# A change to a kernel

A Trainium2 kernel in raw Bass for eight cores. Each change is traced through the code before it is run; then its result is given, and at the end why.

## The inputs

From the reference program:

~~~python
D_MODEL = 2048
BATCH = 8
SEQ = 2048
DEPTH = 1
N_META = 16
POOL_WIDTH = D_MODEL // 2
POOL_WINDOWS = (2, 4, 8, 16)
N_POOL_GROUPS = len(POOL_WINDOWS)
POOL_GROUP_DIM = POOL_WIDTH // N_POOL_GROUPS
CONV_WIDTH = D_MODEL // 2
CONV_KERNEL = 31
D_FF = 4 * D_MODEL
IN_COLS = POOL_WIDTH + 2 * CONV_WIDTH + 2 * D_MODEL
RMS_EPS = 1e-6
LN_EPS = 1e-5
def setup_inputs(seed: int = 0) -> dict:
    key = jax.random.key(seed)
    ks = jax.random.split(key, 24)
    f32 = jnp.float32
    n = lambda k, shape, s: jax.random.normal(k, shape, f32) * s
    gain = lambda k, shape: 1.0 + 0.05 * jax.random.normal(k, shape, f32)
    return {
        "x": jax.random.normal(ks[0], (BATCH, SEQ, D_MODEL), f32),
        "meta": n(ks[1], (N_META, D_MODEL), 1.0),
        "g_pre_mix": gain(ks[2], (DEPTH, D_MODEL)),
        "w_in": n(ks[3], (DEPTH, D_MODEL, IN_COLS), D_MODEL ** -0.5),
        "w_pool_grp": n(ks[4], (DEPTH, N_POOL_GROUPS, POOL_GROUP_DIM, POOL_GROUP_DIM), POOL_GROUP_DIM ** -0.5),
        "pool_scale": gain(ks[5], (DEPTH, POOL_WIDTH)),
        "w_pool_out": n(ks[6], (DEPTH, POOL_WIDTH, D_MODEL), POOL_WIDTH ** -0.5),
        "w_dw": n(ks[7], (DEPTH, CONV_KERNEL, CONV_WIDTH), CONV_KERNEL ** -0.5),
        "b_dw": n(ks[8], (DEPTH, CONV_WIDTH), 0.02),
        "conv_ln_g": gain(ks[9], (DEPTH, CONV_WIDTH)),
        "conv_ln_b": n(ks[10], (DEPTH, CONV_WIDTH), 0.02),
        "w_conv_out": n(ks[11], (DEPTH, CONV_WIDTH, D_MODEL), CONV_WIDTH ** -0.5),
        "w_o": n(ks[12], (DEPTH, D_MODEL, D_MODEL), D_MODEL ** -0.5),
        "g_post_mix": gain(ks[13], (DEPTH, D_MODEL)),
        "g_pre_mlp": gain(ks[14], (DEPTH, D_MODEL)),
        "w_up": n(ks[15], (DEPTH, D_MODEL, D_FF), D_MODEL ** -0.5),
        "w_down": n(ks[16], (DEPTH, D_FF, D_MODEL), D_FF ** -0.5),
        "g_post_mlp": gain(ks[17], (DEPTH, D_MODEL)),
    }
~~~

## The kernel

This version passes the check below. Parts that the changes do not touch are left out, as marked.

~~~python
import contextlib
import numpy as np
import concourse.bass as bass
import concourse.mybir as mybir
from concourse.bass_utils import run_bass_kernel_spmd
F32 = mybir.dt.float32
BF16 = mybir.dt.bfloat16
AF = mybir.ActivationFunctionType
ALU = mybir.AluOpType
AX = mybir.AxisListType
D = 2048
SEQ = 2048
NMETA = 16
CW = 1024
KCONV = 31
TP = 1024
NPASS = SEQ // TP
RMS_EPS = 1e-6
# ... lines 19 to 30 left out
    def up(self, sem, *step):
        n = self.now.get(sem, 0) + 1
        self.now[sem] = n
        assert self.value.setdefault((sem,) + step, n) == n, (sem, step)
        return 1
    def at(self, sem, *step):
        if self.strict:
            return self.value[(sem,) + step]
        return self.value.get((sem,) + step, 1)
class Dry:
    def then_inc(self, sem, n):
        return self
    def wait_ge(self, sem, n):
        return self
# ... lines 45 to 48 left out
def build_program():
    nc = bass.Bass("TRN2", target_bir_lowering=False, dynamic_dma_scratch_size=DMA_SCRATCH)
    def din(name, shape):
        return nc.dram_tensor(name, list(shape), F32, kind="ExternalInput").ap()
    x_d = din("x", [16, 128, SEQ])
# ... lines 54 to 63 left out
    h_d = nc.dram_tensor("h_keep", [16, 128, SEQ], F32, kind="Internal").ap()
# ... lines 65 to 72 left out
        at = ptr[0]
# ... lines 74 to 76 left out
    wdw = cst[:, 0:248]
    gpm, gpl, gqm, gql = (cst[:, 248 + 16 * i:264 + 16 * i] for i in range(4))
    psc, bdw, lng, lnb = (cst[:, 312 + 8 * i:320 + 8 * i] for i in range(4))
# ... lines 80 to 83 left out
    wgrp = sb(room(4096), [128, 4, 2, 256], BF16, "wgrp")
# ... lines 85 to 93 left out
    U = sb(U0, [128, 2, 16, 512], BF16, "u")
    F = sb(F0, [128, 2, 16, 512], F32, "f")
# ... lines 96 to 98 left out
    hid = sb(H0, [128, 16, TP], BF16, "hid")
    cc = sb(H0, [128, 8, TP], F32, "cc")
    pB = [[sb(H0 + 4096 * j + 2048 * h, [128, 512], BF16, f"pB{j}_{h}") for j in range(8)] for h in range(2)]
    hsq = sb(H0, [128, 8, 512], F32, "hsq")
    vst = sb(H0 + 16384, [128, 2, TP], F32, "vst")
    sgst = sb(H0 + 24576, [128, 2, TP], F32, "sgst")
    aa = sb(A0, [128, 8, 1056], BF16, "aa")
    pA = sb(P0, [128, 8, TP], BF16, "pA")
    def piece(i, name):
        return sb(S0 + 2048 * i, [128, 512], F32, name)
# ... lines 109 to 120 left out
    i_r = [r_o, piece(7, "ri1")]
    xsq0 = [accY, accH]
    metaT = sb(S0 + 2048, [128, 16, 16], F32, "metaT")
    msq = sb(S0 + 3072, [128, 16, 16], F32, "msq")
# ... lines 125 to 127 left out
    mss = sb(S0 + 1536, [128, 16], F32, "mss")
    mrt = sb(S0 + 1600, [128, 16], F32, "mrt")
# ... lines 130 to 140 stand in the diff
    users = [[] for _ in range(8)]
    def add_tile(name, src, slot):
        i = len(tiles)
        tile_no[name] = i
        tiles.append(src)
# ... lines 146 to 150 left out
    for s in range(NPASS):
        ahead = [((kind, s, t), w_in_d[IN_AT[kind] + t]) for kind, t in FRONT]
# ... lines 153 to 157 left out
        for i, (name, src) in enumerate(ahead):
# ... lines 159 to 163 left out
        for i, (name, src) in enumerate(back):
# ... lines 165 to 169 left out
    def cols(s, h):
        return slice(s * TP + h * 512, s * TP + h * 512 + 512)
# ... lines 172 to 175 left out
    LAST = NPASS - 1
    T = Counts()
    BK = {}
    with contextlib.ExitStack() as es:
        def semaphore(name):
            return es.enter_context(nc.semaphore("s_" + name))
        mm_done, act_done, dve_done = semaphore("mm_done"), semaphore("act_done"), semaphore("dve_done")
        tile_in = [semaphore(f"tile{i}") for i in range(8)]
        x0_in = [semaphore(f"x0_{i}") for i in range(8)]
        x1_in = [semaphore(f"x1_{i}") for i in range(4)]
# ... lines 186 to 191 stand in the diff
        cst_in, meta_in, wgrp_in = (semaphore(n) for n in ("cst_in", "meta_in", "wgrp_in"))
# ... lines 193 to 203 stand in the diff
            def take(i, step, by):
                if freed[i] is not None:
# ... lines 206 to 210 left out
            def next_bank(step, by):
                i = ring[0] % 6
                ring[0] += 1
                return take(i, step, by)
            def arrive(name):
                i = tile_no[name]
                e.wait_ge(tile_in[slot_of[i]], 16 * slot_use[i])
                return slots[slot_of[i]]
            def leave(name):
                T.value[("mm", "tile", tile_no[name])] = T.now["mm"]
            def group(step, by, w, n, c0, nk, rhs, pace=None, cols_n=512):
                bk = next_bank(step, by)
                for k in range(nk):
                    if pace is not None:
                        pace(k)
                    inst = e.matmul(bk[:, 0:cols_n], lhsT=w[:, k * n + c0:k * n + c0 + 128], rhs=rhs(k), start=(k == 0),
                                    stop=(k == nk - 1))
                inst.then_inc(mm_done, T.up("mm", *step))
            def raw_tile(kind, h, w):
# ... lines 230 to 237 stand in the diff
                        if k == 15:
                            inst.then_inc(mm_done, T.up("mm", *steps[oc]))
            def meta_group(kind, j, w, c0, i):
                step = ("m" + kind, j)
                bk = take(6 + i, step, "act")
                for k in range(16):
                    inst = e.matmul(bk[:, 0:16], lhsT=w[:, k * 256 + c0:k * 256 + c0 + 128], rhs=uTm[:, k, :],
                                    start=(k == 0), stop=(k == 15))
                inst.then_inc(mm_done, T.up("mm", *step))
# ... lines 247 to 256 left out
            def in_tile(kind, s, t, w, halves):
                for h in halves:
                    for oc in range(2):
                        group((kind, s, 2 * t + oc, h), "act", w, 256, oc * 128, 16, lambda k: U[:, h, k, :], u_pace(s, h))
            def in_tile_pairs(kind, s, t, w):
                for oc in range(2):
                    for h in range(2):
                        group((kind, s, 2 * t + oc, h), "act", w, 256, oc * 128, 16, lambda k: U[:, h, k, :], u_pace(s, h))
# ... lines 265 to 268 left out
            for s in range(NPASS):
                if s == 0:
# ... lines 271 to 280 left out
                    for (kind, t), w in zip(RAW, held):
                        raw_tile(kind, 1, w)
                        if kind == "g":
                            e.wait_ge(dve_done, T.at("dve", "a0", 1, 15))
                            ones_sum(("N1", 0, 1), accH, "act")
                    e.wait_ge(dve_done, T.at("dve", "uTm"))
                    for (kind, t), w in zip(RAW, held):
# ... lines 288 to 300 stand in the diff
                    leave((kind, s, t))
                    if s > 0 and (kind, t) == ("v", 0):
                        e.wait_ge(dve_done, T.at("dve", "af", s - 1, 1, 15))
# ... lines 304 to 323 stand in the diff
                        e.wait_ge(act_done, T.at("act", "grp", s, 7, 1))
                    for j in (2 * pr, 2 * pr + 1):
                        group(("ya", s, h, j), "dve", w, 512, (j % 4) * 128, 8, lambda k: pA[:, k, h * 512:(h + 1) * 512])
                    if pr % 2 == 1:
                        leave(("po", s, h, pr // 2))
# ... lines 329 to 402 left out
                for g, (h, c0, n) in enumerate(groups(s)):
                    for t in range(8):
# ... lines 405 to 412 left out
                        if t == 0 and g > 0:
                            h0, d0, n0 = groups(s)[g - 1]
# ... lines 415 to 417 left out
            h, c0, n = groups(LAST)[last]
            e.wait_ge(dve_done, T.at("dve", "af", LAST, last, 15))
            ones_sum(("NF", LAST, last), (accY, accH)[h][:, c0:c0 + n], "act", 6, n)
        def scalar(e):
            def root(step, dst, n=512, bias=eps[:, 0:1]):
# ... lines 423 to 448 stand in the diff
                bk = bank_of(kind, s, j, h)
                half = slice(h * 512, (h + 1) * 512)
                if kind == "v":
                    if j >= 2:
                        e.wait_ge(dve_done, T.at("dve", "glu", s, j - 2))
                    e.activation(out=vst[:, j % 2, half], in_=bk, func=AF.Copy).then_inc(
                        act_done, T.up("act", "v", s, j, h))
                elif kind == "g":
                    if j >= 2:
                        e.wait_ge(dve_done, T.at("dve", "glu", s, j - 2))
                    e.activation(out=sgst[:, j % 2, half], in_=bk, func=AF.Sigmoid).then_inc(
                        act_done, T.up("act", "g", s, j, h))
                elif kind == "z":
                    if j >= 4:
                        e.wait_ge(dve_done, T.at("dve", "zkeep", s, j - 4))
                    elif s == 0:
                        e.wait_ge(dve_done, T.at("dve", "u", 0, 0, 15))
                    else:
                        e.wait_ge(out_kept[0], 64 * s)
# ... lines 468 to 477 stand in the diff
                e.wait_ge(mm_done, T.at("mm", "m" + kind, j))
                bk = bank_of("m" + kind, j)
                if kind == "v":
                    e.activation(out=vm[:, j, :], in_=bk[:, 0:16], func=AF.Copy).then_inc(act_done, T.up("act", "mv", j))
                elif kind == "g":
                    e.activation(out=sgm[:, j, :], in_=bk[:, 0:16], func=AF.Sigmoid).then_inc(
                        act_done, T.up("act", "mg", j))
                else:
                    e.activation(out=halo_z[:, j, :], in_=bk[:, 1:16], func=AF.Copy).then_inc(
                        act_done, T.up("act", "mz", j))
# ... lines 488 to 495 left out
            def ln_root(s, h):
                e.wait_ge(dve_done, T.at("dve", "lnq", s, h))
                e.activation(out=acq, in_=acq, func=AF.Sqrt, bias=eps[:, 1:2]).then_inc(act_done, T.up("act", "lnsd", s, h))
            def ln_silu(s, h, j):
                e.wait_ge(dve_done, T.at("dve", "lnscale", s, h, j))
                e.activation(out=pB[h][j], in_=cc[:, j, h * 512:(h + 1) * 512], func=AF.Silu, scale=lng[:, j:j + 1],
                             bias=lnb[:, j:j + 1]).then_inc(act_done, T.up("act", "pB", s, h, j))
            n_hq = 0
            for s in range(NPASS):
                if s == 0:
# ... lines 506 to 509 left out
                            e.activation(out=sgst[:, j, half], in_=sgst[:, j, half], func=AF.Sigmoid).then_inc(
                                act_done, T.up("act", "g", 0, j, h))
# ... lines 512 to 550 stand in the diff
                    if oc == 0:
                        e.wait_ge(dve_done, T.at("dve", "m", s, h, 15))
                    bk = bank_of("y", s, h, oc)
                    e.activation(out=F[:, h, oc, :], in_=bk, func=AF.Copy).then_inc(act_done, T.up("act", "yc", s, h, oc))
                    e.activation(out=bk, in_=bk, func=AF.Square).then_inc(act_done, T.up("act", "yq", s, h, oc))
# ... lines 556 to 567 left out
                def relu(q, jj, h, n):
                    e.wait_ge(mm_done, T.at("mm", "up", s, q, jj, h))
                    if n >= NRS:
                        e.wait_ge(dve_done, T.at("dve", "rs", s, n - NRS))
                    e.activation(out=rs[n % NRS], in_=bank_of("up", s, q, jj, h), func=AF.Relu).then_inc(
                        act_done, T.up("act", "up", s, q, jj, h))
# ... lines 574 to 580 stand in the diff
                    ln_silu(s, 1, j)
                root(("NO", s, 0), r_o)
# ... lines 583 to 615 left out
                for q in range(1, 4):
                    for jj in range(16):
# ... lines 618 to 620 left out
                        if q == 1 and jj == 1:
                            for h in range(2):
                                e.wait_ge(mm_done, T.at("mm", "NH", s, h))
                                e.activation(out=e4[h], in_=bank_of("NH", s, h), func=AF.Square,
                                             scale=4.0 * RMS_EPS ** 0.5 / D, bias=eps[:, 2:3]).then_inc(
                                    act_done, T.up("act", "NH", s, h))
                        if q == 2 and jj == 1 and s + 1 < NPASS:
                            root(("N1", s + 1, 0), n_r[0])
                            root(("N1", s + 1, 1), n_r[1])
# ... lines 630 to 636 stand in the diff
                            e.activation(out=banks[7], in_=rowX[r % 3], func=AF.Square).then_inc(
                                act_done, T.up("act", "q1", s + 1, h, k))
                for g, (h, c0, w) in enumerate(groups(s)):
                    for oc in range(16):
                        part = F[:, h, oc, c0:c0 + w]
# ... lines 642 to 651 left out
            h, c0, w = groups(LAST)[last]
            root(("NF", LAST, last), e4[h][:, c0:c0 + w], w, bias=0.0)
        def vector(e):
            def add(out, a, b, *step):
                return e.tensor_tensor(out=out, in0=a, in1=b, op=ALU.add).then_inc(dve_done, T.up("dve", *step))
# ... lines 657 to 661 left out
            e.memset(eps[:, 0:1], RMS_EPS)
            e.memset(eps[:, 1:2], LN_EPS)
# ... lines 664 to 673 stand in the diff
                acc = xsq0[h]
                e.wait_ge(act_done, T.at("act", "q0", h, k))
                if k > 1:
                    e.wait_ge(dve_done, T.at("dve", "a0", h, k - 1))
                add(acc, acc, hsq[:, (h * 16 + k) % 8, :], "a0", h, k)
            def scaled(h, k):
                if k == 0:
                    e.wait_ge(mm_done, T.at("mm", "z", 0, 1, h))
                e.scalar_tensor_tensor(out=U[:, h, k, :], in0=F[:, h, k, :], scalar=gpm[:, k:k + 1], in1=i_r[h],
                                       op0=ALU.mult, op1=ALU.mult).then_inc(dve_done, T.up("dve", "u", 0, h, k))
            def raw_evict(kind, h):
                half = slice(h * 512, (h + 1) * 512)
# ... lines 686 to 692 stand in the diff
                    e.tensor_tensor(out=out, in0=bank_of(kind, 0, j, h), in1=i_r[h], op=ALU.mult).then_inc(
                        dve_done, T.up("dve", kind, 0, j, h))
# ... lines 695 to 728 stand in the diff
            for k in range(16):
                scaled(1, k)
            raw_evict("z", 1)
            def tail(s, h, k):
                if k < 16:
# ... lines 734 to 743 stand in the diff
                e.wait_ge(act_done, T.at("act", "fg", LAST, g, 4 * i + 3))
                e.tensor_tensor(out=part, in0=part, in1=e4[h][:, c0:c0 + w].unsqueeze(1).broadcast_to([128, 4, w]),
                                op=ALU.mult).then_inc(dve_done, T.up("dve", "fr", LAST, g, i))
                if c0 == 0:
# ... lines 748 to 750 left out
            for s in range(NPASS):
# ... lines 752 to 755 left out
                def glu(j):
# ... lines 757 to 771 left out
                    if s + 1 < NPASS:
                        e.wait_ge(dve_done, T.at("dve", "ahalo", s, j))
                        e.tensor_copy(out=halo_a[:, j, :], in_=aa[:, j, 1024:1054]).then_inc(
                            dve_done, T.up("dve", "akeep", s, j))
                def tap(j, k, c0, n):
# ... lines 777 to 790 stand in the diff
                    for k in range(k0, k1):
# ... lines 792 to 799 stand in the diff
                        e.wait_ge(dve_done, T.at("dve", "z", s, j, 1))
# ... lines 801 to 806 left out
                    src = z
                    for i in range(j // 2 + 1):
# ... lines 809 to 811 left out
                        src = pt[i % 2]
# ... lines 813 to 816 left out
                def sum_c(h, j):
                    half = slice(h * 512, (h + 1) * 512)
                    e.wait_ge(dve_done, T.at("dve", "tap", s, j, h, KCONV - 1))
                    if j > 1:
                        e.wait_ge(dve_done, T.at("dve", "acs", s, h, j - 1))
                    add(acs, cc[:, 0, half] if j == 1 else acs, cc[:, j, half], "acs", s, h, j)
                def sum_q(h, j):
                    e.wait_ge(act_done, T.at("act", "csq", s, h, j))
                    if j > 1:
                        e.wait_ge(dve_done, T.at("dve", "acq", s, h, j - 1))
                    add(acq, acq, csq[j % 2], "acq", s, h, j)
# ... lines 828 to 890 left out
                def square_hid(q, jj, h, n):
                    e.wait_ge(act_done, T.at("act", "up", s, q, jj, h))
                    e.tensor_tensor(out=hid[:, jj, h * 512:(h + 1) * 512], in0=rs[n % NRS], in1=rs[n % NRS],
                                    op=ALU.mult).then_inc(dve_done, T.up("dve", "hid", s, q, jj, h))
# ... lines 895 to 922 stand in the diff
                sum_q(0, 5)
                sum_c(0, 6)
# ... lines 925 to 957 stand in the diff
                gate_a(1, 0)
# ... lines 959 to 993 left out
                for q in range(1, 4):
# ... lines 995 to 1001 left out
                    if q < 3:
                        for oc in range(16):
                            for h in range(2):
# ... lines 1005 to 1007 left out
                                if q == 1 and s + 1 < NPASS:
                                    i = oc * 2 + h
                                    hh, k = i // 16, i % 16
# ... lines 1011 to 1017 left out
                def f_sum(g, oc):
                    h, c0, w = groups(s)[g]
                    acc = (accY, accH)[h][:, c0:c0 + w]
                    e.wait_ge(act_done, T.at("act", "fq", s, g, oc))
                    if oc > 0:
                        e.wait_ge(dve_done, T.at("dve", "af", s, g, oc - 1))
                    add(acc, bank_of("dn3", s, g, oc)[:, 0:w], e4[h][:, c0:c0 + w] if oc == 0 else acc, "af", s, g, oc)
# ... lines 1025 to 1033 stand in the diff
                    for oc in range(17):
                        if oc < 16:
                            part = F[:, h, oc, c0:c0 + w]
                            e.wait_ge(mm_done, T.at("mm", "dn3", s, g, oc))
# ... lines 1038 to 1054 left out
            h, c0, w = groups(LAST)[last]
            inverse(e4[h][:, c0:c0 + w], "NF", LAST, last)
            for i in range(4):
                last_tail(last, i)
# ... lines 1059 to 1069 stand in the diff
                    e.wait_ge(mm_done, T.at("mm", "tile", slot_before[i]))
                if i in after_conv:
                    for j in (4, 5, 6, 7):
                        e.wait_ge(dve_done, T.at("dve", "tap", after_conv[i], j, 1, KCONV - 1))
                if i in after_pool:
                    e.wait_ge(mm_done, T.at("mm", "ya", after_pool[i], 1, 15))
                e.dma_start(out=slots[slot_of[i]], in_=src).then_inc(tile_in[slot_of[i]], 16)
        def sync(e):
            e.dma_start(out=cst, in_=cst_d).then_inc(cst_in, 16)
            for g in range(8):
# ... lines 1080 to 1085 stand in the diff
            def keep_out(s, h, g):
# ... lines 1087 to 1104 stand in the diff
                    if k >= 8:
                        e.wait_ge(dve_done, T.at("dve", "h", s, 0, k - 8))
# ... lines 1107 to 1133 stand in the diff
            e.wait_ge(mm_done, T.at("mm", "up", LAST, 3, 15, 1))
            def last_rows(h, i):
                e.dma_start(out=rowU[:, 4 * i:4 * i + 4, :],
                            in_=h_d[4 * i:4 * i + 4].rearrange("k p t -> p k t")[:, :, cols(LAST, h)]).then_inc(
# ... lines 1138 to 1199 left out
~~~

## The check

Each version is built for the chip and then run in the instruction-level simulator with its race detector on. The run must end, and the outputs must be finite and agree with the reference within bounds. A version can fail by a data race, a semaphore race, a deadlock, NaN or inf, wrong values, a read of memory that it has not written, or a refusal by the build. The simulator fills memory that was never written with NaN and refuses most reads of bytes that still belong to an earlier tile.

## Change 1, to the kernel above

~~~diff
--- before.py
+++ after.py
@@ -130,11 +130,13 @@
     rowA = [cc[:, i, 0:512] for i in range(8)]
     rowB = [sb(H0 + 16384 + 2048 * i, [128, 512], F32, f"rowB{i}") for i in range(8)]
     rowX = [piece(2 + i, f"rowX{i}") for i in range(3)]
+    rowV = [piece(2 + i, f"rowV{i}") for i in range(6)]
     rowU = sb(U0, [128, 16, 512], F32, "rowU")
     banks = [nc.alloc_psum_tensor(f"pb{i}", [128, 512], F32).ap() for i in range(8)]
-    GATES = [(kind, t) for t in range(8) for kind in ("ga", "gb")]
-    FRONT = [("v", 0), ("g", 0), ("z", 0), ("z", 1), ("v", 1), ("g", 1), ("z", 2), ("z", 3), ("v", 2), ("g", 2),
-             ("v", 3), ("g", 3)] + GATES
+    GATES = [(kind, t) for t in range(8) for kind in ("ga", "gb") if (kind, t) != ("gb", 1)]
+    FRONT = [("v", 0), ("g", 0), ("z", 0), ("z", 1), ("gb", 1), ("v", 1), ("g", 1), ("z", 2), ("z", 3), ("v", 2),
+             ("g", 2), ("v", 3), ("g", 3)] + GATES
+    FULL, LATE = (0, 1, 2, 3, 4, 5), (6, 7)
     IN_AT = {"z": 0, "v": 4, "g": 8, "ga": 12, "gb": 20}
     RAW = FRONT[:3]
     tiles, tile_no, slot_of, slot_use, slot_before = [], {}, [], [], []
@@ -186,6 +188,7 @@
         rowA_in = [semaphore(f"rowA{i}") for i in range(8)]
         rowB_in = [semaphore(f"rowB{i}") for i in range(8)]
         rowX_in = [semaphore(f"rowX{i}") for i in range(3)]
+        rowV_in = [semaphore(f"rowV{i}") for i in range(6)]
         rowU_in = [semaphore(f"rowU{i}") for i in range(4)]
         h_kept = [semaphore(f"h_kept{i}") for i in range(2)]
         out_kept = [semaphore(f"out_kept{i}") for i in range(2)]
@@ -193,11 +196,10 @@
         block = es.enter_context(nc.Block())
         def bank_of(*step):
             return banks[BK.get(step, 0)]
-        def rowX_no(kind, s, h, k):
-            per_pass = 64 + 32
-            at = {"X": 0, "U": 32, "H": 64}[kind]
-            assert s < LAST or kind != "H"
-            return (s - 1 if kind != "H" else s) * per_pass + at + h * 16 + k
+        def rowX_no(s, h, k):
+            return (s - 1) * 32 + h * 16 + k
+        def rowV_no(kind, s, h, k):
+            return ((s - 1) * 64 if kind == "U" else s * 64 + 32) + h * 16 + k
         def tensor(e):
             ring = [0]
             freed = [None] * 8
@@ -230,8 +232,10 @@
                 steps = [(kind, 0, oc, h) for oc in range(2)]
                 bks = [next_bank(step, "dve") for step in steps]
                 for k in range(16):
-                    if kind == "v":
+                    if kind == "v" and h == 0:
                         e.wait_ge(dve_done, T.at("dve", "ux", h, k))
+                    elif kind == "v":
+                        e.wait_ge(act_done, T.at("act", "ux", h, k))
                     for oc in range(2):
                         inst = e.matmul(bks[oc], lhsT=w[:, k * 256 + oc * 128:k * 256 + oc * 128 + 128], rhs=U[:, h, k, :],
                                         start=(k == 0), stop=(k == 15))
@@ -288,13 +292,31 @@
                         for oc in range(2):
                             meta_group(kind, oc, w, oc * 128, oc)
                         leave((kind, 0, t))
-                n_gate = 0
-                for kind, t in FRONT[3 if s == 0 else 0:]:
+                    pair = [(kind, t, arrive((kind, 0, t))) for kind, t in FRONT[3:5]]
+                    for h in range(2):
+                        for kind, t, w in pair:
+                            in_tile(kind, 0, t, w, (h,))
+                    for oc in range(2):
+                        meta_group("z", 2 + oc, pair[0][2], oc * 128, oc)
+                    for kind, t, w in pair:
+                        leave((kind, 0, t))
+                def group_maps():
+                    if s == 0:
+                        e.wait_ge(wgrp_in, 16)
+                    for g in range(4):
+                        e.wait_ge(dve_done, T.at("dve", "dsb", s, 2 * g + 1))
+                        for h in range(2):
+                            for dj in range(2):
+                                bk = next_bank(("grp", s, 2 * g + dj, h), "act")
+                                for kc in range(2):
+                                    inst = e.matmul(bk, lhsT=wgrp[:, g, kc, dj * 128:(dj + 1) * 128],
+                                                    rhs=pA[:, 2 * g + kc, h * 512:(h + 1) * 512], start=(kc == 0),
+                                                    stop=(kc == 1))
+                                inst.then_inc(mm_done, T.up("mm", "grp", s, 2 * g + dj, h))
+                n_gate = 1 if s == 0 else 0
+                for kind, t in FRONT[5 if s == 0 else 0:]:
                     w = arrive((kind, s, t))
-                    if s == 0 and (kind, t) == ("z", 1):
-                        in_tile(kind, s, t, w, (0, 1))
-                    else:
-                        in_tile_pairs(kind, s, t, w)
+                    in_tile_pairs(kind, s, t, w)
                     if s == 0 and kind in ("v", "g", "z"):
                         for oc in range(2):
                             meta_group(kind, 2 * t + oc, w, oc * 128, oc)
@@ -304,20 +326,10 @@
                         ones_sum(("NF", s - 1, 1), accH, "act")
                     if kind in ("ga", "gb"):
                         n_gate += 1
-                        if n_gate == 13:
+                        if n_gate == 11:
+                            group_maps()
+                        if n_gate == (15 if s == 0 else 14):
                             ln_sums(s, 0)
-                if s == 0:
-                    e.wait_ge(wgrp_in, 16)
-                for g in range(4):
-                    e.wait_ge(dve_done, T.at("dve", "dsb", s, 2 * g + 1))
-                    for h in range(2):
-                        for dj in range(2):
-                            bk = next_bank(("grp", s, 2 * g + dj, h), "act")
-                            for kc in range(2):
-                                inst = e.matmul(bk, lhsT=wgrp[:, g, kc, dj * 128:(dj + 1) * 128],
-                                                rhs=pA[:, 2 * g + kc, h * 512:(h + 1) * 512], start=(kc == 0),
-                                                stop=(kc == 1))
-                            inst.then_inc(mm_done, T.up("mm", "grp", s, 2 * g + dj, h))
                 def pooled(h, pr):
                     w = arrive(("po", s, h, pr // 2))
                     if pr == 0 and h == 0:
@@ -423,26 +435,34 @@
                 e.wait_ge(mm_done, T.at("mm", *step))
                 e.activation(out=dst, in_=bank_of(*step)[:, 0:n], func=AF.Sqrt, scale=1.0 / D,
                              bias=bias).then_inc(act_done, T.up("act", *step))
+            def x_square(h, k):
+                n = h * 16 + k
+                if k == 0:
+                    dst = xsq0[h]
+                else:
+                    if n >= 8 and (n - 8) % 16:
+                        e.wait_ge(dve_done, T.at("dve", "a0", (n - 8) // 16, (n - 8) % 16))
+                    dst = hsq[:, n % 8, :]
+                e.activation(out=dst, in_=F[:, h, k, :], func=AF.Square).then_inc(act_done, T.up("act", "q0", h, k))
             e.wait_ge(dve_done, T.at("dve", "consts"))
-            for h in range(2):
-                for k in range(16):
-                    if h == 0:
-                        e.wait_ge(x0_in[k // 2], 16)
-                    else:
-                        e.wait_ge(x1_in[k // 4], 16)
-                    n = h * 16 + k
-                    if k == 0:
-                        dst = xsq0[h]
-                    else:
-                        if n >= 8 and (n - 8) % 16:
-                            e.wait_ge(dve_done, T.at("dve", "a0", (n - 8) // 16, (n - 8) % 16))
-                        dst = hsq[:, n % 8, :]
-                    e.activation(out=dst, in_=F[:, h, k, :], func=AF.Square).then_inc(act_done, T.up("act", "q0", h, k))
-                if h == 0:
-                    e.wait_ge(meta_in, 16)
-                    e.activation(out=msq, in_=metaT, func=AF.Square).then_inc(act_done, T.up("act", "msq"))
-                    root(("N1", 0, 0), i_r[0])
-                    root(("NM",), mrt, 16)
+            e.wait_ge(cst_in, 16)
+            for k in range(16):
+                e.wait_ge(x0_in[k // 2], 16)
+                x_square(0, k)
+            e.wait_ge(meta_in, 16)
+            e.activation(out=msq, in_=metaT, func=AF.Square).then_inc(act_done, T.up("act", "msq"))
+            for k in range(8):
+                e.wait_ge(x1_in[k // 4], 16)
+                e.activation(out=U[:, 1, k, :], in_=F[:, 1, k, :], func=AF.Copy, scale=gpm[:, k:k + 1]).then_inc(
+                    act_done, T.up("act", "ux", 1, k))
+            root(("N1", 0, 0), i_r[0])
+            root(("NM",), mrt, 16)
+            for k in range(8, 16):
+                e.wait_ge(x1_in[k // 4], 16)
+                e.activation(out=U[:, 1, k, :], in_=F[:, 1, k, :], func=AF.Copy, scale=gpm[:, k:k + 1]).then_inc(
+                    act_done, T.up("act", "ux", 1, k))
+            for k in range(16):
+                x_square(1, k)
             root(("N1", 0, 1), i_r[1])
             def in_evict(kind, s, j, h):
                 e.wait_ge(mm_done, T.at("mm", kind, s, j, h))
@@ -468,10 +488,13 @@
                     e.activation(out=zx[j % 4][:, 15 + h * 512:527 + h * 512], in_=bk, func=AF.Copy).then_inc(
                         act_done, T.up("act", "z", s, j, h))
                 else:
-                    if j == 0:
+                    if j == 2 and kind == "gb":
+                        if s == 0:
+                            e.wait_ge(dve_done, T.at("dve", "u", 0, h, 15))
+                        else:
+                            e.wait_ge(out_kept[h], 64 * s)
+                    elif j == 0:
                         e.wait_ge(dve_done, T.at("dve", "zkeep", s, 7))
-                        if s > 0:
-                            e.wait_ge(out_kept[1], 64 * s)
                     e.activation(out=(gsa if kind == "ga" else gsb)[h][:, j, :], in_=bk, func=AF.Sigmoid).then_inc(
                         act_done, T.up("act", kind, s, j, h))
             def meta_evict(kind, j):
@@ -512,39 +535,62 @@
                     for kind, t in RAW:
                         for j in range(2):
                             meta_evict(kind, j)
+                def first_tap(j):
+                    e.wait_ge(dve_done, T.at("dve", "ahalo", s, j if j < 4 else 7))
+                    e.activation(out=cc[:, j, :], in_=aa[:, j, 0:TP], func=AF.Identity,
+                                 scale=wdw[:, j * KCONV:j * KCONV + 1], bias=bdw[:, j:j + 1]).then_inc(
+                        act_done, T.up("act", "tap0", s, j))
+                def group_evict():
+                    for g in range(4):
+                        for h in range(2):
+                            e.wait_ge(mm_done, T.at("mm", "grp", s, 2 * g + 1, h))
+                            for dj in range(2):
+                                j = 2 * g + dj
+                                e.activation(out=pA[:, j, h * 512:(h + 1) * 512], in_=bank_of("grp", s, j, h),
+                                             func=AF.Copy, scale=psc[:, j:j + 1]).then_inc(
+                                    act_done, T.up("act", "grp", s, j, h))
                 n_gate = 0
-                for kind, t in FRONT[3 if s == 0 else 0:]:
-                    if s == 0 and (kind, t) == ("z", 1):
+                if s == 0:
+                    for h in range(2):
+                        for kind, t in FRONT[3:5]:
+                            for oc in range(2):
+                                in_evict(kind, 0, 2 * t + oc, h)
+                        if h == 0:
+                            first_tap(0)
+                            first_tap(1)
+                    for oc in range(2):
+                        meta_evict("z", 2 + oc)
+                    n_gate = 1
+                for kind, t in FRONT[5 if s == 0 else 0:]:
+                    for oc in range(2):
                         for h in range(2):
-                            for oc in range(2):
-                                in_evict(kind, s, 2 * t + oc, h)
-                    else:
-                        for oc in range(2):
-                            for h in range(2):
-                                in_evict(kind, s, 2 * t + oc, h)
+                            in_evict(kind, s, 2 * t + oc, h)
                     if s == 0 and kind in ("v", "g", "z"):
                         for oc in range(2):
                             meta_evict(kind, 2 * t + oc)
                     if s > 0 and (kind, t) == ("v", 0):
                         root(("NF", s - 1, 1), e4[1], bias=0.0)
+                    if s > 0 and (kind, t) == ("z", 1):
+                        first_tap(0)
+                        first_tap(1)
+                    if (kind, t) == ("z", 3):
+                        first_tap(2)
+                        first_tap(3)
                     if kind in ("ga", "gb"):
                         n_gate += 1
-                        if n_gate in (1, 6, 9, 12):
-                            j = {1: 0, 6: 2, 9: 4, 12: 6}[n_gate]
+                        if n_gate in (4, 6):
+                            first_tap(n_gate)
+                            first_tap(n_gate + 1)
+                        if n_gate in (3, 8, 12, 15):
+                            j = {3: 0, 8: 2, 12: 4, 15: 6}[n_gate] if s == 0 else {3: 0, 8: 2, 12: 4, 15: 6}[n_gate]
                             conv_square(s, 0, j)
                             conv_square(s, 0, j + 1)
-                        if n_gate == 14:
-                            ln_root(s, 0)
-                for g in range(4):
-                    for h in range(2):
-                        e.wait_ge(mm_done, T.at("mm", "grp", s, 2 * g + 1, h))
-                        for dj in range(2):
-                            j = 2 * g + dj
-                            e.activation(out=pA[:, j, h * 512:(h + 1) * 512], in_=bank_of("grp", s, j, h), func=AF.Copy,
-                                         scale=psc[:, j:j + 1]).then_inc(act_done, T.up("act", "grp", s, j, h))
-                    ln_silu(s, 0, 2 * g)
-                    ln_silu(s, 0, 2 * g + 1)
-                for j in range(4):
+                        if n_gate == 11:
+                            group_evict()
+                ln_root(s, 0)
+                for j in range(8):
+                    ln_silu(s, 0, j)
+                for j in range(6):
                     conv_square(s, 1, j)
                 def y_evict(h, oc):
                     e.wait_ge(mm_done, T.at("mm", "y", s, h, oc))
@@ -574,7 +620,7 @@
                 for oc in range(16):
                     y_evict(0, oc)
                     if oc == 11:
-                        for j in range(4, 8):
+                        for j in LATE:
                             conv_square(s, 1, j)
                 ln_root(s, 1)
                 for j in range(8):
@@ -630,7 +676,7 @@
                     if q == 1 and s + 1 < NPASS:
                         for i in range(32):
                             h, k = i // 16, i % 16
-                            r = rowX_no("X", s + 1, h, k)
+                            r = rowX_no(s + 1, h, k)
                             e.wait_ge(rowX_in[r % 3], 16 * (r // 3 + 1))
                             if i > 0:
                                 e.wait_ge(dve_done, T.at("dve", "a1", s + 1, (i - 1) // 16, (i - 1) % 16))
@@ -664,10 +710,7 @@
             e.memset(eps[:, 2:3], 4.0 * RMS_EPS ** 1.5)
             e.memset(halo_a, 0.0).then_inc(dve_done, T.up("dve", "consts"))
             def raw_u(h, k):
-                if h == 0:
-                    e.wait_ge(x0_in[k // 2], 16)
-                else:
-                    e.wait_ge(x1_in[k // 4], 16)
+                e.wait_ge(x0_in[k // 2], 16)
                 e.tensor_scalar(out=U[:, h, k, :], in0=F[:, h, k, :], scalar1=gpm[:, k:k + 1], scalar2=None,
                                 op0=ALU.mult).then_inc(dve_done, T.up("dve", "ux", h, k))
             def x_sum(h, k):
@@ -686,7 +729,7 @@
                 for j in range(2):
                     e.wait_ge(mm_done, T.at("mm", kind, 0, j, h))
                     if kind == "z":
-                        e.wait_ge(dve_done, T.at("dve", "u", 0, 0, 15))
+                        e.wait_ge(dve_done, T.at("dve", "u", 0, 0, 4))
                         out = zx[j][:, 15 + h * 512:527 + h * 512]
                     else:
                         out = (vst if kind == "v" else sgst)[:, j, half]
@@ -695,34 +738,30 @@
             e.wait_ge(cst_in, 16)
             for k in range(16):
                 raw_u(0, k)
-                if k >= 5:
-                    x_sum(0, k - 4)
-            for k in range(12, 16):
+                if k >= 10:
+                    x_sum(0, k - 9)
+            for k in range(7, 16):
                 x_sum(0, k)
             e.wait_ge(act_done, T.at("act", "msq"))
             e.tensor_reduce(out=mss, in_=msq.rearrange("p k t -> p t k"), axis=AX.X, op=ALU.add).then_inc(
                 dve_done, T.up("dve", "mss"))
-            for k in range(4):
-                raw_u(1, k)
             inverse(i_r[0], "N1", 0, 0)
             raw_evict("v", 0)
             raw_evict("g", 0)
-            for k in range(4, 12):
-                raw_u(1, k)
             inverse(mrt, "NM")
             e.tensor_tensor(out=msq, in0=metaT, in1=mrt.unsqueeze(1).broadcast_to([128, 16, 16]), op=ALU.mult).then_inc(
                 dve_done, T.up("dve", "mscale"))
             e.wait_ge(dve_done, T.at("dve", "mscale"))
             e.tensor_tensor(out=uTm, in0=msq, in1=gpm.unsqueeze(2).broadcast_to([128, 16, 16]), op=ALU.mult).then_inc(
                 dve_done, T.up("dve", "uTm"))
-            for k in range(1, 12):
-                x_sum(1, k)
-            for k in range(12, 16):
-                raw_u(1, k)
-                x_sum(1, k)
-            for k in range(16):
+            for k in range(5):
                 scaled(0, k)
             raw_evict("z", 0)
+            for k in range(5, 16):
+                scaled(0, k)
+                x_sum(1, k - 4)
+            for k in range(12, 16):
+                x_sum(1, k)
             inverse(i_r[1], "N1", 0, 1)
             raw_evict("v", 1)
             raw_evict("g", 1)
@@ -734,10 +773,10 @@
                     e.scalar_tensor_tensor(out=F[:, h, k, :], in0=F[:, h, k, :], scalar=gql[:, k:k + 1], in1=e4[h],
                                            op0=ALU.mult, op1=ALU.mult).then_inc(dve_done, T.up("dve", "fr", s, h, k))
                 if k > 0:
-                    n = rowX_no("H", s, h, k - 1)
-                    e.wait_ge(rowX_in[n % 3], 16 * (n // 3 + 1))
+                    n = rowV_no("H", s, h, k - 1)
+                    e.wait_ge(rowV_in[n % 6], 16 * (n // 6 + 1))
                     e.wait_ge(dve_done, T.at("dve", "fr", s, h, k - 1))
-                    add(F[:, h, k - 1, :], F[:, h, k - 1, :], rowX[n % 3], "fin", s, h, k - 1)
+                    add(F[:, h, k - 1, :], F[:, h, k - 1, :], rowV[n % 6], "fin", s, h, k - 1)
             def last_tail(g, i):
                 h, c0, w = groups(LAST)[g]
                 part = F[:, h, 4 * i:4 * i + 4, c0:c0 + w]
@@ -777,14 +816,12 @@
                     w = wdw[:, j * KCONV + k:j * KCONV + k + 1]
                     out = cc[:, j, c0:c0 + n]
                     h = 0 if n == 512 and c0 == 0 else 1
-                    if k == 0:
-                        e.wait_ge(dve_done, T.at("dve", "ahalo", s, j))
-                        e.tensor_scalar(out=out, in0=aa[:, j, c0:c0 + n], scalar1=w, scalar2=bdw[:, j:j + 1],
-                                        op0=ALU.mult, op1=ALU.add).then_inc(dve_done, T.up("dve", "tap", s, j, h, 0))
+                    if k == 1:
+                        e.wait_ge(act_done, T.at("act", "tap0", s, j))
                     else:
                         e.wait_ge(dve_done, T.at("dve", "tap", s, j, h, k - 1))
-                        e.scalar_tensor_tensor(out=out, in0=aa[:, j, c0 + k:c0 + k + n], scalar=w, in1=out, op0=ALU.mult,
-                                               op1=ALU.add).then_inc(dve_done, T.up("dve", "tap", s, j, h, k))
+                    e.scalar_tensor_tensor(out=out, in0=aa[:, j, c0 + k:c0 + k + n], scalar=w, in1=out, op0=ALU.mult,
+                                           op1=ALU.add).then_inc(dve_done, T.up("dve", "tap", s, j, h, k))
                     if n == TP:
                         T.value[("dve", "tap", s, j, 0, k)] = T.now.get("dve", 1)
                 def taps(js, k0, k1):
@@ -792,8 +829,8 @@
                         for j in js:
                             tap(j, k, 0, TP)
                 def half_taps(h, js, n0, n1):
-                    for n in range(n0, min(n1, KCONV * len(js))):
-                        tap(js[n % len(js)], n // len(js), h * 512, 512)
+                    for n in range(n0, min(n1, (KCONV - 1) * len(js))):
+                        tap(js[n % len(js)], 1 + n // len(js), h * 512, 512)
                 def pool(j):
                     z = zx[j % 4]
                     if s == 0 and j < 2:
@@ -895,28 +932,28 @@
                     T.value[("dve", "rs", s, n)] = T.now.get("dve", 1)
                 glu(0)
                 glu(1)
-                taps((0, 1), 0, 16)
+                taps((0, 1), 1, 16)
                 for j in range(4):
                     pool(j)
                 glu(2)
                 glu(3)
                 taps((0, 1), 16, KCONV)
+                glu(4)
+                glu(5)
                 for j in range(4, 8):
                     pool(j)
-                glu(4)
-                glu(5)
-                taps((2, 3), 0, 16)
+                taps((2, 3), 1, 10)
                 glu(6)
                 glu(7)
-                taps((2, 3), 16, KCONV)
+                taps((2, 3), 10, KCONV)
                 sum_c(0, 1)
                 sum_q(0, 1)
-                half_taps(0, (4, 5), 0, 64)
+                taps((4, 5), 1, KCONV)
                 sum_c(0, 2)
                 sum_c(0, 3)
                 sum_q(0, 2)
                 sum_q(0, 3)
-                half_taps(0, (6, 7), 0, 64)
+                half_taps(0, LATE, 0, 60)
                 sum_c(0, 4)
                 sum_c(0, 5)
                 sum_q(0, 4)
@@ -925,33 +962,29 @@
                 sum_c(0, 7)
                 sum_q(0, 6)
                 sum_q(0, 7)
-                late = (4, 5, 6, 7)
-                half_taps(1, late, 0, 12)
+                ahead = 4 if s == 0 else 16
+                half_taps(1, LATE, 0, ahead)
                 ln_stats(0)
-                half_taps(1, late, 12, 16)
+                half_taps(1, LATE, ahead, ahead + 4)
                 inverse(acq, "lnsd", s, 0)
                 for j in range(9):
                     if j < 8:
                         ln_shift(0, j)
                     if j > 0:
                         ln_scale(0, j - 1)
-                half_taps(1, late, 16, 28)
                 for pr in range(8):
                     gate_a(0, pr)
-                    half_taps(1, late, 28 + 4 * pr, 30 + 4 * pr)
+                    if 1 <= pr < 6:
+                        sum_c(1, pr)
+                        sum_q(1, pr)
+                    else:
+                        half_taps(1, LATE, ahead + 4 + 2 * (pr if pr == 0 else pr - 5), ahead + 6 + 2 * (pr if pr == 0 else pr - 5))
                     gate_b(0, pr)
-                    half_taps(1, late, 30 + 4 * pr, 32 + 4 * pr)
-                sum_c(1, 1)
-                sum_c(1, 2)
-                sum_c(1, 3)
-                sum_q(1, 1)
-                sum_q(1, 2)
-                sum_q(1, 3)
                 for oc in range(16):
-                    half_taps(1, late, 60 + 7 * oc, 67 + 7 * oc)
+                    half_taps(1, LATE, ahead + 10 + 5 * oc, ahead + 15 + 5 * oc)
                     y_sum(0, oc)
                     if oc == 9:
-                        for j in (4, 5, 6, 7):
+                        for j in LATE:
                             sum_c(1, j)
                             sum_q(1, j)
                 ln_stats(1)
@@ -1025,9 +1058,9 @@
                     T.value[("dve", "dn3", s, g, oc)] = T.now.get("dve", 1)
                 def next_u(i):
                     h, k = i // 16, i % 16
-                    r = rowX_no("U", s + 1, h, k)
-                    e.wait_ge(rowX_in[r % 3], 16 * (r // 3 + 1))
-                    e.scalar_tensor_tensor(out=U[:, h, k, :], in0=rowX[r % 3], scalar=gpm[:, k:k + 1],
+                    r = rowV_no("U", s + 1, h, k)
+                    e.wait_ge(rowV_in[r % 6], 16 * (r // 6 + 1))
+                    e.scalar_tensor_tensor(out=U[:, h, k, :], in0=rowV[r % 6], scalar=gpm[:, k:k + 1],
                                            in1=n_r[h], op0=ALU.mult, op1=ALU.mult).then_inc(
                         dve_done, T.up("dve", "u", s + 1, h, k))
                 for g, (h, c0, w) in enumerate(groups(s)):
@@ -1059,11 +1092,11 @@
         def gpsimd(e):
             for i, src in enumerate(tiles):
                 if i == 1:
-                    e.wait_ge(x0_in[5], 16)
+                    e.wait_ge(x0_in[2], 16)
                 if i == 2:
                     e.wait_ge(x0_in[7], 16)
                 if i == 3:
-                    e.wait_ge(x1_in[2], 16)
+                    e.wait_ge(x1_in[1], 16)
                 if i == 5:
                     e.dma_start(out=wgrp.rearrange("p a b c -> p (a b c)"), in_=w_grp_d).then_inc(wgrp_in, 16)
                 if slot_before[i] is not None:
@@ -1080,6 +1113,7 @@
                 e.dma_start(out=F[:, 0, 2 * g:2 * g + 2, :],
                             in_=x_d[2 * g:2 * g + 2].rearrange("k p t -> p k t")[:, :, cols(0, 0)]).then_inc(x0_in[g], 16)
             e.dma_start(out=metaT.rearrange("p k t -> p (k t)"), in_=meta_d).then_inc(meta_in, 16)
+            e.wait_ge(tile_in[1], 16)
             for g in range(4):
                 e.dma_start(out=F[:, 1, 4 * g:4 * g + 4, :],
                             in_=x_d[4 * g:4 * g + 4].rearrange("k p t -> p k t")[:, :, cols(0, 1)]).then_inc(x1_in[g], 16)
@@ -1087,18 +1121,21 @@
                 e.wait_ge(dve_done, T.at("dve", "fin", s, h, 4 * g + 3))
                 e.dma_start(out=out_d[4 * g:4 * g + 4].rearrange("k p t -> p k t")[:, :, cols(s, h)],
                             in_=F[:, h, 4 * g:4 * g + 4, :]).then_inc(out_kept[h], 16)
-            def row_x(kind, s, h, k, src):
-                n = rowX_no(kind, s, h, k)
+            def row_x(s, h, k):
+                n = rowX_no(s, h, k)
                 if n >= 3:
-                    at = (n - 3) % 96
-                    p, hh, kk = (n - 3) // 96, at % 32 // 16, at % 16
+                    e.wait_ge(act_done, T.at("act", "q1", s, (n - 3) % 32 // 16, (n - 3) % 16))
+                e.dma_start(out=rowX[n % 3], in_=x_d[k][:, cols(s, h)]).then_inc(rowX_in[n % 3], 16)
+            def row_v(kind, s, h, k):
+                n = rowV_no(kind, s, h, k)
+                if n >= 6:
+                    p, at = (n - 6) // 64, (n - 6) % 64
                     if at < 32:
-                        e.wait_ge(act_done, T.at("act", "q1", p + 1, hh, kk))
-                    elif at < 64:
-                        e.wait_ge(dve_done, T.at("dve", "u", p + 1, hh, kk))
+                        e.wait_ge(dve_done, T.at("dve", "u", p + 1, at // 16, at % 16))
                     else:
-                        e.wait_ge(dve_done, T.at("dve", "fin", p, hh, kk))
-                e.dma_start(out=rowX[n % 3], in_=src[k][:, cols(s, h)]).then_inc(rowX_in[n % 3], 16)
+                        e.wait_ge(dve_done, T.at("dve", "fin", p, at % 32 // 16, at % 16))
+                src = x_d if kind == "U" else h_d
+                e.dma_start(out=rowV[n % 6], in_=src[k][:, cols(s, h)]).then_inc(rowV_in[n % 6], 16)
             for s in range(NPASS):
                 e.wait_ge(mm_done, T.at("mm", "yb", s, 0, 15))
                 for k in range(16):
@@ -1107,27 +1144,28 @@
                     e.dma_start(out=rowA[k % 8], in_=x_d[k][:, cols(s, 0)]).then_inc(rowA_in[k % 8], 16)
                 e.wait_ge(mm_done, T.at("mm", "yb", s, 1, 15))
                 for k in range(16):
-                    if k == 8:
-                        e.wait_ge(dve_done, T.at("dve", "h", s, 0, 15))
-                        e.dma_start(out=h_d.rearrange("k p t -> p k t")[:, :, cols(s, 0)], in_=F[:, 0, :, :]).then_inc(
-                            h_kept[0], 16)
                     if k < 8:
                         e.wait_ge(dve_done, T.at("dve", "h", s, 0, 12 + k // 2))
                     else:
                         e.wait_ge(dve_done, T.at("dve", "h", s, 1, k - 8))
                     e.dma_start(out=rowB[k % 8], in_=x_d[k][:, cols(s, 1)]).then_inc(rowB_in[k % 8], 16)
+                e.dma_start(out=h_d.rearrange("k p t -> p k t")[:, :, cols(s, 0)], in_=F[:, 0, :, :]).then_inc(
+                    h_kept[0], 16)
                 e.wait_ge(dve_done, T.at("dve", "h", s, 1, 15))
                 e.dma_start(out=h_d.rearrange("k p t -> p k t")[:, :, cols(s, 1)], in_=F[:, 1, :, :]).then_inc(
                     h_kept[1], 16)
                 if s < LAST:
                     e.wait_ge(dve_done, T.at("dve", "ah", s, 1, 15))
-                    for kind in ("X", "U"):
-                        for h in range(2):
-                            for k in range(16):
-                                row_x(kind, s + 1, h, k, x_d)
                     for h in range(2):
                         for k in range(16):
-                            row_x("H", s, h, k, h_d)
+                            row_x(s + 1, h, k)
+                    e.wait_ge(dve_done, T.at("dve", "hid", s, 3, 15, 1))
+                    for h in range(2):
+                        for k in range(16):
+                            row_v("U", s + 1, h, k)
+                    for h in range(2):
+                        for k in range(16):
+                            row_v("H", s, h, k)
                             if k % 4 == 3 and k > 3:
                                 keep_out(s, h, k // 4 - 1)
                         keep_out(s, h, 3)
~~~

### Trace

1. Hunks in order.
- Setup: `rowV` over pieces 2 to 7. `FRONT` gains ("gb", 1) after ("z", 1), and `GATES` loses it. `FULL, LATE`.
- Semaphores and numbering: `rowV_in[6]`; `rowX_no` and `rowV_no` replace one 96-row numbering.
- Tensor: `raw_tile` takes half 1 of `ux` from the Scalar queue. The first pair (z 1, gb 1) runs by halves. `group_maps` moves to `n_gate == 11`. `ln_sums(s, 0)` moves from 13 to `15 if s == 0 else 14`.
- Scalar: x squares and `ux` for half 1 are reordered. New waits for gb j=2. `first_tap` is added, `conv_square` moves to gates 3, 8, 12, 15, `group_evict` to gate 11, `ln_root` and `ln_silu` after the loop, and six half-1 squares come before y.
- Vector: raw and scaled order, z eviction on `u 0 0 4`, taps from k=1, new half-tap counts, rows from `rowV`.
- GpSimd and sync: earlier x thresholds, wait on `tile_in[1]`, moved h store, `row_x` and `row_v`.

2. Start-up waits. Sync issues all x0 loads and meta, then `e.wait_ge(tile_in[1], 16)`. GpSimd issues tile 1 after `x0_in[2]`, which needs nothing from x1. Tile 3 waits `x1_in[1]`, issued after tile 1 lands. No loop is formed.

3. Half 1 of `ux`. Scalar writes `U[:, 1, k, :]` with `scale=gpm[:, k:k + 1]`, and `cst_in` is now waited for first. `raw_tile` waits `act ux 1 k`. A per-partition SBUF scale is a legal ACTIVATE operand. `scaled(1, 0)` overwrites that half only after `mm z 0 1 1`, the last raw reader. That closes it.

4. Does `first_tap(0)` between the two halves stall pass 0? Scalar waits `ahalo 0 0`, from Vector's `glu(0)`. Vector reaches it after `raw_evict("z", 1)`, whose raw matmuls precede the pair on Tensor. Scalar has evicted the four half-0 banks by then, and the sigmoids and meta evictions came earlier. It moves on.

5. Does `first_tap` overwrite live data? `cc[:, j, :]` is 4096 B per j at H0. `vst` at H0+16384 covers cc 4 and 5; `sgst` at H0+24576 covers cc 6 and 7. For j >= 4 the wait is `ahalo s 7`, which follows the last glu, the last reader of both. For j = 0 to 3 the bytes in pass 0 were `hsq`, whose last x_sum precedes `glu(0)` on Vector. No overwrite of live data appears.

6. Tap coverage. `taps((0, 1), 1, 16)` then 16 to 31 is complete; `(2, 3)` is 1 to 10 then 10 to 31. `half_taps(0, LATE, 0, 60)` covers 30 taps times 2 channels. Half 1 in pass 0: 0 to 4, 4 to 8, then gate pr=0 gives 8 to 10, pr=6 gives 10 to 12, pr=7 gives 12 to 14. The oc loop begins at `ahead + 10` = 14 and by oc=9 reaches 14 + 50 = 64, capped at 60. In pass 1 it starts at 26 and passes 60 as well. All taps exist before `sum_c(1, 6)`.

7. Rows. `row_v` n=0 is issued after `hid s 3 15 1`, so the relu temporaries are consumed, and the `q1` reads of `rowX` precede the q=3 relus on Scalar. `rowV_no("U", 1, 0, 0)` = 0, and `rowV_no("H", 0, 0, 0)` = 32. Row 38 waits at=32, that is `fin 0 0 0`, which matches slot 2. Each slot has its own semaphore. Whether `n_r` shares pieces 5 to 7 stands in left-out lines.

8. Gate counting in `gb 1`. Pass 0 sets `n_gate` to 1 by hand on both Tensor and Scalar. Pass 1 starts at 0 on both, and gb 1 inside `FRONT` makes it 1. Fourteen later means 15 and the last gate is 16. The two queues number tiles alike in both passes.

9. `group_maps` at 11. Tensor waits `dsb s 7`, from `pool(7)`. Vector gets there after taps (0, 1), needing first taps 0 and 1 and all z evictions, all before any gate past 1 on Scalar. Scalar evicts tile 11 and then the groups in Tensor's bank order. No cycle.

10. `ln_sums(s, 0)` in pass 0. It sums `acs` and `acq` across partitions, so it needs the last accumulation, `acq 0 0 7`. Vector's `sum_q(0, 7)` does `e.wait_ge(act_done, T.at("act", "csq", s, h, j))`. Scalar issues `conv_square(0, 0, 7)` at `n_gate` 15, after evicting tile 15. Tensor calls `ln_sums` at 15, after issuing tile 15. The count fits: no tile that Scalar still needs is behind the wait.

11. The same in pass 1. Tensor calls `ln_sums(1, 0)` at `n_gate` 14. Is `csq 1 0 7` available by then? Scalar's table is `{3: 0, 8: 2, 12: 4, 15: 6}[n_gate]` in both branches of the `if s == 0`, and the tuple is (3, 8, 12, 15). So squares 6 and 7 are issued only after `in_evict` of the fifteenth gate tile.
- That eviction begins with `e.wait_ge(mm_done, T.at("mm", kind, s, j, h))`.
- Those matmuls stand behind `ln_sums` on Tensor.
- Tensor waits for `acq 1 0 7`; Vector waits for `csq 1 0 7`; Scalar waits for gate 15; Tensor has not issued gate 15.

12. Can anything break that ring? `LAST` is 1, so pass 1 runs. Matmuls start and complete in program order by the Trainium skill's TensorE page, so gate 15 cannot overtake a blocked `ln_sums`. The body of `ln_sums` is left out, but `ln_stats(0)` on Vector comes after `sum_q(0, 7)` and consumes its result, and the old code called it at 13 after squares 6 and 7 at 12. A version without the wait would read `acq` unfinished, so it would be wrong too.

13. Remaining spots, briefly. gb j=2 waits `u 0 h 15` or `out_kept[h]` at 64 in pass 1: four stores of 16 per half. The z eviction on `u 0 0 4` frees F rows 0 to 4, 10240 B; two zx buffers of at least 1039 floats take about 8.3 KB if they start at F0, a placement that is left out. The h store for half 0 waits on `h s 1 7`, later than `h s 0 15`.

14. Weighing. The layout questions on `gsb`, `zx` and `n_r` are possible at most, on unseen lines. The ring in pass 1 among Tensor, Vector and Scalar holds on every schedule given the printed order. The forecast is a run that gets through pass 0 and stops for ever near the fourteenth gate tile of pass 1.

Verdict before the run: it deadlocks (chance of passing: 5 in 100).

### Result

The version deadlocked.

~~~text
DeadlockException: Deadlock detected!
simulate(): machine quiescent with 5 timeline(s) still parked — deadlock:
  Core 0: ACT waits for PE, PE waits for DVE, DVE waits for ACT.
  Core 0: ACT is stuck at I-18203 (EventSemaphore, just before kernel.py:498): s_mm_done (Sem100) is 639 and must be >= 642. PE I-10295 (Matmult, kernel.py:253) would add 1, but comes 2 instructions after I-10293, where PE is stuck; 386 more instructions would add to it.
  Core 0: PE is stuck at I-10293 (EventSemaphore, just before kernel.py:253): s_dve_done (Sem102) is 1465 and must be >= 1467. DVE I-22228 (TensorTensor, kernel.py:702) would add 1, but comes 2 instructions after I-22226, where DVE is stuck; 654 more instructions would add to it.
  Core 0: DVE is stuck at I-22226 (EventSemaphore, just before kernel.py:702): s_act_done (Sem101) is 732 and must be >= 737. ACT I-18204 (Activation, kernel.py:498) would add 1, but comes 1 instruction after I-18203, where ACT is stuck; 426 more instructions would add to it.
  Core 0: PL is stuck at I-24022 (EventSemaphore, just before kernel.py:1109): s_mm_done (Sem100) is 639 and must be >= 645. PE I-10295 (Matmult, kernel.py:253) would add 1, but comes 2 instructions after I-10293, where PE is stuck; 386 more instructions would add to it.
  Core 0: SP is stuck at I-24499 (EventSemaphore, just before kernel.py:1144): s_mm_done (Sem100) is 639 and must be >= 681. PE I-10295 (Matmult, kernel.py:253) would add 1, but comes 2 instructions after I-10293, where PE is stuck; 386 more instructions would add to it.
~~~

## Trying a fix

Step 11's ring: PE needs dve_done 1467 (`acq 1 0 7`), DVE needs act_done 737 (`csq 1 0 6`), ACT needs mm_done 642 (gate 15). In pass 1 `ln_sums` must follow gate tile 15; moving it there keeps Scalar's new square schedule.

~~~diff
--- before.py
+++ after.py
@@ -329,5 +329,5 @@
                         if n_gate == 11:
                             group_maps()
-                        if n_gate == (15 if s == 0 else 14):
+                        if n_gate == 15:
                             ln_sums(s, 0)
                 def pooled(h, pr):
~~~

Gate 15's four groups now take mm_done 640 to 643, so Scalar can evict them and issue squares 6 and 7; Vector then supplies `acq 1 0 7`, and `ln_sums` takes 644 and 645 before gate 16. Pass 0 already used this order and got through. The remaining risk is a race in pass 1, or one reported only at the end, on left-out placements of `gsb`, `zx` and `n_r`; the same stages ran in pass 0, so it looks moderate. Chance of passing: 85 in 100.

The patched version passed the check.

The run confirms that with Tensor's call at 15 pass 1 finishes; the patched version was not run on a chip. The patch cures the fault and gives up pass 1's call one gate tile earlier. "Must follow gate tile 15" is true only while Scalar's table stays; squares 6 and 7 at gate 13 or 14 in pass 1 would serve too, since they would still follow squares 4 and 5 at gate 12 and would come before the eviction of gate 15. That `ln_sums` takes two counts is a guess at its left-out body, though the message's counts fit it.

## Why change 1 failed

The rule is that each engine stops at its own wait, so an increment queued behind another engine's unmet wait cannot arrive. It comes from the code and the message. Before the change, Scalar issued squares 6 and 7 at gate 12 and Tensor called `ln_sums` at 13, in both passes. The Trainium skill's page on debugging hangs lists an unsatisfiable set of semaphore waits as a cause of hangs, so a chip would hang too (not run).

The trace in hindsight. Step 11 decided it, with the right ring and the right pass. One detail there is false: "Vector waits for `csq 1 0 7`". DVE needs 737 from 732, and four evictions of gate 15 take 733 to 736, so 737 is square 6; Vector is parked at `sum_q(0, 6)`, ahead of `sum_q(0, 7)`. Step 12 rested on the left-out body of `ln_sums`; PE's unmet wait for 1467 settles that it waits on Vector. Step 7 left `n_r` open and step 13 the placement of `zx`. The patched version keeps those lines and passes the check.

To carry over. When a change moves a cross-engine sum inside a loop, compare for each pass the iteration where the consumer blocks with the iteration where the producer issues its last input. The producer's must not depend on work queued behind the consumer's wait.
